# A change to a kernel

A Trainium2 kernel in raw Bass. Each change is traced through the code before it is run; then its result is given, and at the end why.

## The inputs

From the reference program:

~~~python
D_MODEL = 1024
BATCH = 1
SEQ = 256
DEPTH = 2
CHUNK = 64
D_A = D_MODEL // 2
S5_H = 16
S5_G = D_A // S5_H
S5_P = 64
DT_MIN = 1e-3
DT_MAX = 1e-1
D_B = D_MODEL - D_A
POOL_WINDOWS = (2, 4, 8, 16)
POOL_GROUPS = len(POOL_WINDOWS)
POOL_C = D_B // POOL_GROUPS
SB_HEADS = 16
SB_HEAD_DIM = D_MODEL // SB_HEADS
SB_BLOCK = 128
N_EXPERTS = 16
N_EXPERT_GROUPS = 4
EXPERTS_PER_GROUP = N_EXPERTS // N_EXPERT_GROUPS
TOP_K = 2
D_EXPERT = 512
PLE_DIM = 256
DEEPNORM_ALPHA = (2 * DEPTH) ** 0.25
DEEPNORM_BETA = (8 * DEPTH) ** -0.25
LN_EPS = 1e-5
N_EVEN = (DEPTH + 1) // 2
N_ODD = DEPTH // 2
F32 = jnp.float32
DEPTH_2 = 4
N_MIXERS = 3
N_CONV_LAYERS = (DEPTH_2 + 2) // 3
N_LRU_LAYERS = (DEPTH_2 + 1) // 3
N_MLA_LAYERS = DEPTH_2 // 3
CONV_WIDTH = 3
LRU_WIDTH = 1280
LRU_BLOCKS = 10
LRU_BLOCK_W = LRU_WIDTH // LRU_BLOCKS
LRU_CONV_WIDTH = 4
LRU_C = 8.0
MLA_HEADS = 8
Q_LORA_RANK = 384
KV_LORA_RANK = 256
QK_NOPE_DIM = 128
QK_ROPE_DIM = 64
V_HEAD_DIM = 128
Q_BLOCK = 128
def setup_inputs(seed=0):
    out = dict(first_inputs(seed))
    for name, value in second_inputs(seed + 1).items():
        if name != "x":
            out[name + "_2"] = value
    return out
def setup_inputs(seed=0):
    import zlib
    import numpy as np
    out = dict(_drawn_inputs(seed))
    spreads = {}
    factors = {'s5_lambda_re': 8.0,
     's5_c_im': 2.755,
     'lru_conv_b_2': 8.0,
     'lru_gate_a_b_2': 8.0,
     'lru_gate_x_b_2': 8.0,
     'mla_q_norm_2': 8.0,
     'mla_kv_norm_2': 8.0,
     'mla_qn_norm_2': 8.0,
     'mla_qr_norm_2': 8.0,
     'mla_kn_norm_2': 8.0,
     'mla_kr_norm_2': 8.0}
    for name, (base, spread) in spreads.items():
        noise = np.random.default_rng([zlib.crc32(name.encode()), seed]).standard_normal(out[name].shape)
        drawn = base * np.exp(spread * noise) if base else spread * noise
        out[name] = jnp.asarray(drawn.astype(out[name].dtype))
    for name, factor in factors.items():
        out[name] = (out[name] * factor).astype(out[name].dtype)
    return out
~~~

## The kernel

This version passes the check below. Parts that the changes do not touch are left out, as marked.

~~~python
import math
import concourse.bass as bass
import numpy as np
from concourse import mybir
from contextlib import ExitStack
from itertools import groupby
F32 = mybir.dt.float32
F32R = mybir.dt.float32r
BF16 = mybir.dt.bfloat16
I32 = mybir.dt.int32
ACT = mybir.ActivationFunctionType
ALU = mybir.AluOpType
AX = mybir.AxisListType
D = 1024
T = 256
P = 128
KC = D // P
TT = T // P
HALF = D // 2
BLOCKS_PER_TILE = 8
SLAB = 4
SLABS_PER_TILE = BLOCKS_PER_TILE // SLAB
TILE = BLOCKS_PER_TILE * P
RING = 6
LEAD = 4
N_EXPERTS = 16
GROUPS = 4
# ... lines 28 to 33 left out
D_FF = 2816
# ... lines 35 to 38 left out
LRU_CHUNKS = 10
SCRATCH = 13312
# ... lines 41 to 43 left out
STAGES = [("s5",), ("moe", 0), ("sb",), ("moe", 1), ("conv", 0), ("ffn", 0), ("lru",), ("ffn", 1),
# ... lines 45 to 62 left out
    starts, at = [], 0
# ... lines 64 to 69 left out
SIGNALS = {
# ... lines 71 to 82 left out
    "dve": ["step", "start lo", "x", "x_lo", "rms variance", "rstd", "rstd copy", "z", "variance", "c_lo",
            "h", "h_lo", "logits", "groups", "gates", "ple part", "order", "slots", "xg_lo", "y_lo",
            "log mag", "theta", "minus c_im", "rotated", "r", "scanned", "states", "pooled", "pooled lo", "pool out",
            "s5 y", "yg lo", "gated y",
            "k", "v copy", "softplus", "conv c", "conv h", "conv b", "conv out",
# ... lines 88 to 94 stand in the diff
        self.semaphores, self.known = semaphores, known
        self.new, self.count, self.last = {}, {}, None
    def __getitem__(self, name):
        return self.semaphores[name]
    def next(self, name, *index, tile=None):
        self.last = name
        self.count[name] = self.count.get(name, 0) + 1
        self.new[(name,) + index] = self.count[name]
        if tile is not None:
            self.new["tile", tile] = (name, self.count[name])
        return 1
    def at(self, name, *index):
        return self.known[(name,) + index] if self.known else 1
# ... lines 108 to 112 left out
def build(nc, dram, columns, stages, known):
    starts, n_tiles = stream_plan(stages)
    ctx = ExitStack()
    with ctx:
        def sb(name, shape, dtype=F32):
            return ctx.enter_context(nc.sbuf_tensor(name, shape, dtype))
        def sem(name):
            return ctx.enter_context(nc.semaphore(name))
        raw = sb("raw", [P, RING, TILE])
# ... lines 122 to 127 stand in the diff
        c_lo = sb("c_lo", [P, LRU_CHUNKS, T], F32R)
        p_hi = sb("p_hi", [P, 4, T], F32R)
        p_lo = sb("p_lo", [P, 4, T], F32R)
        rw = sb("rw", [P, KC, 2, N_EXPERTS], F32R)
        hidden_buf = sb("hidden_buf", [P, 8, T])
        h1n, silu_h, gated, h = (hidden_buf[:, 2 * i:2 * i + 2, :] for i in range(4))
# ... lines 134 to 137 left out
        var = sb("var", [P, T])
        tmp_r = sb("tmp_r", [P, T])
        tmp_n = sb("tmp_n", [P, T])
        ln_rows = sb("ln_rows", [P, 2, D])
        par = sb("par", [P, columns["total"]])
# ... lines 143 to 145 left out
        ones = sb("ones", [P, P])
        order = sb("order", [P, GROUPS], I32)
        with nc.sbuf_tensor("scr", [P, SCRATCH], F32) as scr:
# ... lines 149 to 154 left out
        psum = [ctx.enter_context(nc.psum_tensor(f"bank{i}", [P, 2 * T], F32)) for i in range(8)]
        Q, Y = psum[:4], psum[4:]
        raw_in = [sem(f"raw_in{i}") for i in range(RING)]
        hi_done = sem("hi_done")
        lo_done = sem("lo_done")
        xt_in = sem("xt_in")
        x_in = sem("x_in")
        par_in = sem("par_in")
        p_in = sem("p_in")
        pos_in = sem("pos_in")
        s5_in = sem("s5_in")
# ... lines 166 to 168 left out
        did = {who: Did({name: sem(f"{who}_{name.replace(' ', '_')}") for name in names},
                        known and known[who]) for who, names in SIGNALS.items()}
        pe_did, act_did, dve_did, pool_did = did["pe"], did["act"], did["dve"], did["pool"]
        def region(at, *shape):
            size = math.prod(shape)
            ap = scr[:, at:at + size]
            if len(shape) == 2:
# ... lines 176 to 181 stand in the diff
            return par[:, at:at + n]
        def pair(ap, i):
            return ap[:, 2 * i:2 * i + 2, :]
        def bank(b):
            return b[:, :].rearrange("p (a t) -> p a t", t=T)
# ... lines 187 to 205 left out
        act_at, dve_at, pe_at = Stream(), Stream(), Stream()
        def split_hi(act, tiles=2):
            for n in range(act_at.tile, min(act_at.tile + tiles, n_tiles)):
                act.wait_ge(raw_in[n % RING], 16 * (n // RING + 1))
                if n >= RING:
                    used, count = pe_did.tile(n - RING)
                    act.wait_ge(used, count)
                nc.scalar.activation(w_hi[:, n % RING, :], raw[:, n % RING, :], ACT.Copy).then_inc(hi_done, 1)
                act_at.tile = n + 1
        def split_lo(dve, tiles=2):
            for n in range(dve_at.tile, min(dve_at.tile + tiles, n_tiles)):
                dve.wait_ge(hi_done, n + 1)
                nc.vector.tensor_tensor(w_lo[:, n % RING, :], raw[:, n % RING, :],
                                        w_hi[:, n % RING, :].bitcast(F32), ALU.subtract).then_inc(lo_done, 1)
                dve_at.tile = n + 1
        def lead_of(st):
            return (starts + [n_tiles])[st] + LEAD
        def block_of(t, b):
            s = slice(b * P, (b + 1) * P)
            return w_hi[:, t % RING, s], w_lo[:, t % RING, s]
# ... lines 226 to 228 left out
        def three(out, hi, lo, xh, xl, start, stop, shared=False):
            nc.tensor.matmul(out, hi, xh, start=start, stop=False, skip_group_check=shared)
            nc.tensor.matmul(out, hi, xl, start=False, stop=False, skip_group_check=shared)
            return nc.tensor.matmul(out, lo, xh, start=False, stop=stop, skip_group_check=shared)
# ... lines 233 to 237 left out
        def next_block(pe):
            t, b = divmod(pe_at.block, BLOCKS_PER_TILE)
            if b == 0:
                pe.wait_ge(lo_done, t + 1)
            pe_at.block += 1
            return t, b
        def signal_product(last, result, t, b):
            tile = t if b == BLOCKS_PER_TILE - 1 else None
            if result:
                last.then_inc(pe_did[result[0]], pe_did.next(*result, tile=tile))
            elif tile is not None:
                last.then_inc(pe_did["tile"], pe_did.next("tile", tile=tile))
        def product(pe, n_out, ks, xh, xl, out, fill, ready=None):
# ... lines 251 to 266 left out
        def before(pe, b):
            for who, label in drained.pop(number(b), []):
                pe.wait_ge(did[who][label[0]], did[who].at(*label))
        def after(b, *users):
            drained[number(b)] = list(users)
# ... lines 272 to 278 left out
        def link(engine, who, ins):
            ins.then_inc(did[who]["step"], did[who].next("step"))
            engine.wait_ge(did[who]["step"], did[who].count["step"])
# ... lines 282 to 359 left out
        def close_dve(dve, st):
            assert dve_at.tile == min(lead_of(st + 1), n_tiles), (st, dve_at.tile)
            if stages[st][0] in LN_STAGES:
                for tt in range(TT):
                    for half in range(2):
                        dve.wait_ge(pe_did["y"], pe_did.at("y", st, tt, half))
                        part = x[:, tt, half_of(half)]
                        if stages[st][0] == "moe":
                            ins = nc.vector.tensor_tensor(part, part, Y[2 * tt + half][:, :], ALU.add)
                        else:
                            if st == 0 and tt + half == 0:
                                dve.wait_ge(x_in, 16)
                            ins = nc.vector.scalar_tensor_tensor(part, part, ALPHA, Y[2 * tt + half][:, :], ALU.mult, ALU.add)
# ... lines 373 to 417 left out
        def first_x_act(act):
            for i in range(4):
                nc.scalar.activation(pair(x_hi, i), pair(x_first, i), ACT.Copy).then_inc(
                    act_did["x_hi"], act_did.next("x_hi", -1, i))
# ... lines 422 to 430 left out
        def input_ready(pe, st, tiles=range(TT)):
            def ready(k):
                if st and kind(st) == "raw":
                    if k % 4 == 0:
                        for tt in tiles:
                            pe.wait_ge(dve_did["x_lo"], dve_did.at("x_lo", st - 1, tt, k // 4))
                elif k % 2 == 0:
                    pe.wait_ge(dve_did["x_lo"], dve_did.at("x_lo", st - 1, k // 2))
            return ready
# ... lines 440 to 653 left out
                    mm.then_inc(pe_did["ple"], pe_did.next("ple", st, tt, half, tile=n if tt == TT - 1 else None))
# ... lines 655 to 767 left out
        def router_act(act):
            nc.scalar.activation(rw[:, :, 0, :], column("router_w", 0, KC * N_EXPERTS).rearrange("p (k e) -> p k e", e=N_EXPERTS), ACT.Copy).then_inc(
                act_did["start hi"], act_did.next("start hi", "router"))
        def router_dve(dve):
            dve.wait_ge(act_did["start hi"], act_did.at("start hi", "router"))
            nc.vector.tensor_tensor(rw[:, :, 1, :], column("router_w", 0, KC * N_EXPERTS).rearrange("p (k e) -> p k e", e=N_EXPERTS),
                                    rw[:, :, 0, :].bitcast(F32), ALU.subtract).then_inc(dve_did["start lo"], dve_did.next("start lo", "router"))
# ... lines 775 to 822 left out
            def v(ins):
                link(dve, "dve", ins)
# ... lines 825 to 1096 left out
            def tt(out, a_, b_, op):
                link(dve, "dve", nc.vector.tensor_tensor(out, a_, b_, op))
# ... lines 1099 to 1358 left out
            def fill(name, g, f, first=False):
                b = psum[f % 8]
                product(pe, 2, KC, x_hi, x_lo, lambda n: (b, bank(b)[:, n, :]), lambda n: (name, st, g) if n else None,
                        input_ready(pe, st) if first else None)
                after(b, ("dve", (name, st, g)))
# ... lines 1364 to 1431 left out
            def v(ins):
                link(dve, "dve", ins)
# ... lines 1434 to 1449 left out
            def v(ins):
                link(dve, "dve", ins)
# ... lines 1452 to 1554 left out
        GROUPS_OF_HEADS = {"k0": (3, 2), "k1": (3, 2), "r": (0, 3), "n0": (0, 3), "n1": (0, 3), "v0": (3, 2), "v1": (3, 2)}
# ... lines 1556 to 1778 left out
        def mla_dve(dve, st):
            def v(ins):
                link(dve, "dve", ins)
# ... lines 1782 to 1841 left out
            def normed(g, rows, cols):
                for tt in range(TT):
                    dst = rows[:, tt, cols].rearrange("p (h d) -> p h d", d=ROPE if g == "r" else P)
                    r = head_stat(head_r, g, tt)
                    nc.vector.tensor_tensor(dst, heads_of(head_bank(g, tt), g), r.unsqueeze(2).to_broadcast([P, r.shape[1], dst.shape[2]]), ALU.mult).then_inc(
# ... lines 1847 to 1884 left out
        TILES_S, SPANS, SPAN = 16, 8, 32
        s5_u = region(0, 4, T)
        s5_v = region(1024, 4, T)
        s5_e = [region(2048 + 512 * i, TILES_S, SPAN) for i in range(2)]
        s5_f = [region(3072 + 512 * i, TILES_S, SPAN) for i in range(2)]
        s5_mag = region(4096, 2, 512)
# ... lines 1891 to 1893 left out
        two_tiles = lambda at, step: scr[:, at:at + 2 * step].rearrange("p (n a) -> p n a", n=2)[:, :, 0:512]
        s5_turned = [[two_tiles(11264, 512), two_tiles(12288, 512)], [two_tiles(1024, 512), two_tiles(4096, 1024)]]
        s5_tanh = region(7168, 4, T)
# ... lines 1897 to 1903 stand in the diff
        s5_dt, s5_m, s5_ang, s5_turns, s5_size, s5_sin, s5_cos, s5_tmp = (cols16(small, i) for i in range(8))
# ... lines 1905 to 1915 stand in the diff
                    pe.wait_ge(act_did["uv"], act_did.at("uv", st, p // 4))
                if p == 0:
                    pe.wait_ge(s5_in, 16)
                for s in (2 * p, 2 * p + 1):
                    b = Q[s % 4]
                    before(pe, b)
                    rows = slice(32 * (s % 4), 32 * (s % 4) + 32)
                    for part in range(2):
                        last = nc.tensor.matmul(bank(b)[:, part, :], s5_b[rows, s // 4, part, :], s5_u[rows, s // 4, :],
                                                start=True, stop=True, skip_group_check=True,
                                                tile_position=(32 * (s % 4), 0))
# ... lines 1927 to 1989 stand in the diff
                    last = nc.scalar.activation(c_hi[:, 4 + 2 * i + n, :], sums[n][:, 2 * i + n, :], ACT.Copy)
                last.then_inc(act_did["pooled hi"], act_did.next("pooled hi", st, i))
            act.wait_ge(pe_did["pooled"], pe_did.at("pooled", st, 1))
            for i in range(2):
# ... lines 1994 to 2006 stand in the diff
                    act_did["glu"], act_did.next("glu", st, i))
            for i in range(2):
                act.wait_ge(dve_did["gated y"], dve_did.at("gated y", st, i))
                nc.scalar.activation(pair(c_hi, i), pair(s5_out, i), ACT.Copy, scale=0.5).then_inc(
                    act_did["c_hi"], act_did.next("c_hi", st, i))
            split_hi(act, lead_of(st + 1) - act_at.tile)
        def complex_times(v, out, a_, b_, t, conjugate=False):
            tt = nc.vector.tensor_tensor
            tt(t[0], a_[0], b_[0], ALU.mult)
            tt(t[1], a_[1], b_[1], ALU.mult)
            tt(t[2], a_[0], b_[1], ALU.mult)
            v(tt(t[3], a_[1], b_[0], ALU.mult))
            tt(out[0], t[0], t[1], ALU.add if conjugate else ALU.subtract)
            v(tt(out[1], t[3], t[2], ALU.subtract if conjugate else ALU.add))
        lam_re, lam_im = column("lam_re", 0, 16), column("lam_im", 0, 16)
        tt, stt, ts = nc.vector.tensor_tensor, nc.vector.scalar_tensor_tensor, nc.vector.tensor_scalar
        s5_k = carry.rearrange("p (a to fr s) -> p a to fr s", a=2, to=2, fr=2)
        def s5_angles_dve(dve, st):
            def v(ins):
                link(dve, "dve", ins)
            dve.wait_ge(s5_par_in, 16)
            dve.wait_ge(act_did["dt"], act_did.at("dt", st))
            tt(s5_m, lam_re, s5_dt, ALU.mult).then_inc(dve_did["log mag"], dve_did.next("log mag", st))
# ... lines 2030 to 2035 left out
        def s5_powers_dve(dve, st):
            def v(ins):
                link(dve, "dve", ins)
# ... lines 2039 to 2041 left out
            dve.wait_ge(act_did["mag"], act_did.at("mag", st))
# ... lines 2043 to 2045 left out
            v(ts(s5_num, lb_re, -1.0, None, ALU.add))
            complex_times(v, (f_re, f_im), (s5_num, lb_im), (lam_re, lam_im), (s5_dt, s5_turns, s5_size, s5_tmp), conjugate=True)
            v(tt(f_re, f_re, s5_den, ALU.mult))
# ... lines 2049 to 2055 stand in the diff
            at = [t[:, 0:16 * n].rearrange("p (s j) -> p s j", j=n) for t in s5_t]
            complex_times(v, [e[:, :, m + 1:m + 1 + n] for e in s5_e], [e[:, :, 1:1 + n] for e in s5_e],
                          [e[:, :, m:m + 1].to_broadcast([P, TILES_S, n]) for e in s5_e], at)
# ... lines 2059 to 2089 stand in the diff
                    s = 2 * p + n
                    dve.wait_ge(pe_did["drive"], pe_did.at("drive", st, s))
                    drive = bank(Q[s % 4]).rearrange("p q (c j) -> p q c j", j=SPAN)
                    for out, f, in ((by_f, s5_f[0]), (by_fi, s5_f[1])):
                        last = tt(out[:, n, :].rearrange("p (q c j) -> p q c j", q=2, j=SPAN), drive,
# ... lines 2095 to 2109 stand in the diff
                    if c == SPANS - 1:
                        ins.then_inc(dve_did["scanned"], dve_did.next("scanned", st, half))
# ... lines 2112 to 2173 stand in the diff
                    dve_did["gated y"], dve_did.next("gated y", st, i))
            for i in range(2):
# ... lines 2176 to 2185 stand in the diff
                w, dst, g = 2 ** level, sums[level % 2], slice(level, 4)
                nc.gpsimd.tensor_copy(dst[:, g, 0:w], src[:, g, 0:w])
                v(nc.gpsimd.tensor_tensor(dst[:, g, w:], src[:, g, w:], src[:, g, 0:T - w], ALU.add))
                src = dst
            count = column("pool_count", 0, 64).rearrange("p (g t) -> p g t", t=16)
# ... lines 2191 to 2209 stand in the diff
            expert_at = {}
            for st, s in enumerate(stages):
                if s[0] == "moe":
                    n = starts[st] + MOE_FIRST
                    for u in range(N_EXPERTS + 1):
                        parts = [(u, part) for part in range(8)] if u < N_EXPERTS else []
# ... lines 2216 to 2218 left out
            sp.dma_start(x_first, dram["xt"]).then_inc(xt_in, 16)
            for n in range(n_tiles):
                if n >= RING:
                    sp.wait_ge(lo_done, n - RING + 1)
# ... lines 2223 to 2225 left out
                else:
                    if at == (0, 0):
                        sp.wait_ge(dve_did["order"], dve_did.at("order", st))
                        first = [sp.value_load(order[0:1, pos:pos + 1]) for pos in range(GROUPS)]
                    u, part = at
                    source = dram["stream"][bass.DynSlice(first[u // 4] + (starts[st] + MOE_FIRST + EXPERT_TILES * (u % 4) + part), 1)].rearrange("a p n -> (a p) n")
                sp.dma_start(raw[:, n % RING, :], source).then_inc(raw_in[n % RING], 16)
            for tt in range(TT):
                for half in range(2):
                    sp.wait_ge(dve_did["x"], dve_did.at("x", len(stages) - 1, tt, half))
                    sp.dma_start(dram["out"][:, tt, half_of(half)], x[:, tt, half_of(half)]).then_inc(out_done, 16)
# ... lines 2237 to 2256 stand in the diff
            act.dma_start(par[:, 0:early], dram["par"][:, 0:early]).then_inc(s5_par_in, 16)
# ... lines 2258 to 2272 stand in the diff
                    s5_act(act, st)
                if s[0] == "moe":
# ... lines 2275 to 2289 left out
        def _(dve):
# ... lines 2291 to 2306 stand in the diff
                    s5_dve(dve, st)
# ... lines 2308 to 2323 left out
        def _(pe):
            pe.wait_ge(pool_did["ones"], pool_did.at("ones"))
# ... lines 2326 to 2344 left out
def blocks(w):
    k, n = w.shape
    return w.reshape(k // P, P, n // P, P).transpose(2, 0, 1, 3).reshape(-1, P, P)
def chunks(v):
    return np.ascontiguousarray(v.reshape(-1, P).T)
def slabs(w):
    k, n = w.shape
    return w.reshape(k // P, P, n // P, P).transpose(0, 2, 1, 3).reshape(-1, P, P)
def ffn_slabs(w1, w3, w2, widths):
    out, at = [], 0
# ... lines 2355 to 2372 left out
    columns, at = {}, 0
# ... lines 2374 to 2378 left out
def kernel(**inputs):
# ... lines 2380 to 2383 left out
    par = np.zeros((P, columns["total"]), np.float32)
# ... lines 2385 to 2437 left out
    for stage in STAGES:
        kind = stage[0]
        if kind == "ffn":
            w = a["ffn_w_gu_2"][stage[1]]
            parts = ffn_slabs(w[:, :D_FF], w[:, D_FF:], a["ffn_w_down_2"][stage[1]], unit_widths())
        elif kind == "moe":
            proj, gate = a["ple_w_proj"][stage[1]], a["ple_w_gate"][stage[1]]
            parts = [slabs(proj[:, :HALF]), slabs(proj[:, HALF:]), slabs(gate[:, :HALF]), slabs(gate[:, HALF:])]
            for e in range(N_EXPERTS):
                w1, w3, w2 = (a[n][stage[1]][e] for n in ("moe_w1", "moe_w3", "moe_w2"))
# ... lines 2448 to 2455 stand in the diff
            parts = [blocks(w[:, :2 * D]), v, slabs(a["sb_w_out"][0])]
        elif kind == "conv":
            w = a["conv_w_in_2"][stage[1]].reshape(D, 3, 4, 2 * P)
            parts = [blocks(w[:, j, i]) for i in range(4) for j in (1, 2, 0)] + [slabs(a["conv_w_out_2"][stage[1]])]
        elif kind == "lru":
            w = blocks(a["lru_w_in_2"][0])
            inner = np.stack([a["lru_gate_a_w_2"][0].reshape(5, 2, P, P), a["lru_gate_x_w_2"][0].reshape(5, 2, P, P)], 1)
            parts = [w[80:], w[:16], inner.reshape(-1, P, P), w[16:80], slabs(a["lru_w_out_2"][0])]
        elif kind == "mla":
            w = a["mla_w_down_2"][0]
            q_rope, kv_ = np.concatenate([w[:, :384], w[:, 640:], w[:, 640:]], 1), w[:, 384:640]
            parts = []
# ... lines 2468 to 2477 left out
    _, n_tiles = stream_plan(STAGES)
# ... lines 2479 to 2493 left out
        dram = {name: nc.dram_tensor(f"in_{name}", v.shape, mybir.dt.from_np(v.dtype), kind="ExternalInput").ap()
                for name, v in arrays.items()}
        dram["out"] = nc.dram_tensor("out_x", (P, TT, D), F32, kind="ExternalOutput").ap()
        return nc, build(nc, dram, columns, STAGES, known)
    _, known = program(None)
# ... lines 2499 to 2502 left out
~~~

## The check

Each version is built for the chip and then run in the instruction-level simulator with its race detector on. The run must end, and the outputs must be finite and agree with the reference within bounds. A version can fail by a data race, a semaphore race, a deadlock, NaN or inf, wrong values, a read of memory that it has not written, or a refusal by the build. The simulator fills memory that was never written with NaN and refuses most reads of bytes that still belong to an earlier tile.

## Change 1, to the kernel above

~~~diff
--- before.py
+++ after.py
@@ -88,7 +88,7 @@
             "rec", "convolved", "gated", "inner lo", "gate", "half bias", "log a", "minus b2",
             "latent", "latent variance", "latent lo", "angle", "head variance", "normed", "rope",
             "turned copy", "minus max", "probabilities"],
-    "pool": ["step", "ones", "window sums", "states"],
+    "pool": ["step", "ones", "window sums"],
 }
 class Did:
     def __init__(self, semaphores, known):
@@ -122,6 +122,8 @@
         w_hi = sb("w_hi", [P, RING, TILE], F32R)
         w_lo = sb("w_lo", [P, RING, TILE], F32R)
         x = sb("x", [P, TT, D])
+        with nc.sbuf_tensor("x_room", [P, 2 * KC * T], F32) as x_room:
+            pass
         x_hi = sb("x_hi", [P, KC, T], F32R)
         x_lo = sb("x_lo", [P, KC, T], F32R)
         c_hi = sb("c_hi", [P, LRU_CHUNKS, T], F32R)
@@ -176,6 +178,8 @@
                 return ap.rearrange("p (a b) -> p a b", b=shape[1])
             if len(shape) == 3:
                 return ap.rearrange("p (a b c) -> p a b c", b=shape[1], c=shape[2])
+            if len(shape) == 4:
+                return ap.rearrange("p (a b c d) -> p a b c d", b=shape[1], c=shape[2], d=shape[3])
             return ap
         def column(name, i=0, n=1):
             at = columns[name] + i
@@ -1897,7 +1901,11 @@
         s5_out = region(8192, 4, T)
         sums = [hidden_buf[:, 0:4, :], hidden_buf[:, 4:8, :]]
         s5_r = scr[:, 7168:11264].rearrange("p (c q s j) -> p q s c j", c=SPANS, q=2, s=8)
-        s5_s = [[h1n, silu_h, gated, h], [region(11264 + 512 * i, 2, T) for i in range(4)]]
+        in_room = lambda at: x_room[:, at:at + 512].rearrange("p (a t) -> p a t", t=T)
+        s5_s = [[in_room(512 * i) for i in range(4)], [in_room(2048 + 512 * i) for i in range(4)],
+                [region(11264 + 512 * i, 2, T) for i in range(4)], [h1n, silu_h, gated, h]]
+        s5_moved = region(11264, 8, 2, 3, 8)
+        ple_raw = ln_rows[:, :, :].rearrange("p a d -> p (a d)")[:, 0:4 * T].rearrange("p (a t) -> p a t", t=T)
         spans = lambda ap: ap.rearrange("p s (c j) -> p s c j", j=SPAN)
         def cols16(buf, i, n=1):
             return buf[:, 16 * i:16 * (i + n)]
@@ -1905,11 +1913,14 @@
         lb_re, lb_im, s5_den, s5_num, f_re, f_im, s5_t2, e32_re, e32_im = (cols16(rstd, i) for i in range(9))
         minus_c_im = [tmp_r, tmp_n]
         carry = rstd[:, 192:256]
-        s5_y_bank = [Y[0], Q[0]]
+        S5_FILLS = (0, 2, 3, 1)
+        S5_POOL_TILES = (4, 14)
+        def s5_y_bank(c):
+            return (Y[0], Y[0], Q[0], Q[3])[c]
         def s5_pe(pe, st):
-            product(pe, 8, KC, x_hi, x_lo, lambda n: (Y[n // 2], bank(Y[n // 2])[:, n % 2, :]),
-                    lambda n: ("uv", st, n // 2) if n % 2 else None, input_ready(pe, st))
-            for f in range(4):
+            def fill(f):
+                product(pe, 2, KC, x_hi, x_lo, lambda n: (Y[f], bank(Y[f])[:, n, :]),
+                        lambda n: ("uv", st, f) if n else None, input_ready(pe, st) if f == 0 else None)
                 after(Y[f], ("act", ("uv", st, f)))
             def drive(p):
                 if p in (0, 4):
@@ -1927,63 +1938,95 @@
                     last.then_inc(pe_did["drive"], pe_did.next("drive", st, s))
                     after(b, ("dve", ("rotated", st, s)))
             def read_out(p):
-                b = s5_y_bank[p // 4]
-                if p % 4 == 0:
+                b = s5_y_bank(p // 2)
+                if p in (0, 4, 6):
                     before(pe, b)
                     if p == 0:
                         pe.wait_ge(dve_did["minus c_im"], dve_did.at("minus c_im", st))
                 pe.wait_ge(dve_did["states"], dve_did.at("states", st, p))
-                pe.wait_ge(pool_did["states"], pool_did.at("states", st, p))
                 for n in range(2):
                     s = 2 * p + n
                     rows = slice(32 * (s % 4), 32 * (s % 4) + 32)
                     minus = minus_c_im[s // 8][:, 32 * (s % 8):32 * (s % 8) + 32]
                     for q, c in enumerate((s5_c[0][:, s, :], s5_c[0][:, s, :], s5_c[1][:, s, :], minus)):
-                        last = nc.tensor.matmul(bank(b)[rows, p // 2 % 2, :], c, s5_s[p % 2][q][:, n, :],
+                        last = nc.tensor.matmul(bank(b)[rows, p // 2 % 2, :], c, s5_s[p % 4][q][:, n, :],
                                                 start=(q == 0), stop=(q == 3), skip_group_check=True,
                                                 tile_position=(0, 32 * (s % 4)))
                 last.then_inc(pe_did["read out"], pe_did.next("read out", st, p))
-            for p in range(6):
-                drive(p)
-            for n in range(4):
-                pe.wait_ge(dve_did["pooled lo"], dve_did.at("pooled lo", st, n // 2))
-                t, b = next_block(pe)
-                hi, lo = block_of(t, b)
-                if n % 2 == 0:
-                    before(pe, Y[2 + n // 2])
-                last = three(bank(Y[2 + n // 2])[:, n % 2, :], hi, lo, c_hi[:, 4 + n, :], c_lo[:, 4 + n, :], True, True)
-                if n % 2:
-                    last.then_inc(pe_did["pooled"], pe_did.next("pooled", st, n // 2))
-                    after(Y[2 + n // 2], ("dve", ("pool out", st, n // 2)))
-            for p in range(4):
-                read_out(p)
+            def pooled():
+                for n in range(4):
+                    pe.wait_ge(dve_did["pooled lo"], dve_did.at("pooled lo", st, n // 2))
+                    t, b = next_block(pe)
+                    hi, lo = block_of(t, b)
+                    if n % 2 == 0:
+                        before(pe, Y[2 + n // 2])
+                    last = three(bank(Y[2 + n // 2])[:, n % 2, :], hi, lo, c_hi[:, 4 + n, :], c_lo[:, 4 + n, :], True, True)
+                    if n % 2:
+                        last.then_inc(pe_did["pooled"], pe_did.next("pooled", st, n // 2))
+                        after(Y[2 + n // 2], ("dve", ("pool out", st, n // 2)))
+            def glu(ks):
+                for k in ks:
+                    if k in (0, 2, 3):
+                        pe.wait_ge(dve_did["yg lo"], dve_did.at("yg lo", st, k))
+                for n in range(4):
+                    b = Q[1 + n // 2]
+                    for k in ks:
+                        t, place = next_block(pe)
+                        hi, lo = block_of(t, place)
+                        if k == 0 and n % 2 == 0:
+                            before(pe, b)
+                        last = three(bank(b)[:, n % 2, :], hi, lo, c_hi[:, k, :], c_lo[:, k, :],
+                                     k == 0 and n % 2 == 0, k == 3, shared=True)
+                        signal_product(last, ("glu", st, n // 2) if k == 3 and n % 2 else None, t, place)
+            fill(0)
+            drive(0)
+            drive(1)
+            fill(2)
+            drive(2)
+            fill(3)
+            drive(3)
+            fill(1)
+            drive(4)
+            drive(5)
+            read_out(0)
+            read_out(1)
+            pooled()
+            read_out(2)
+            drive(6)
+            drive(7)
+            read_out(3)
             after(Y[0], ("dve", ("s5 y", st, 0)))
-            for p in range(6, 8):
-                drive(p)
             outer_pe(pe, st, range(4, KC), 4, 3)
+            glu((0, 1))
             for p in range(4, 8):
                 read_out(p)
-            after(Q[0], ("dve", ("s5 y", st, 1)))
-            product(pe, 4, 4, c_hi, c_lo, lambda n: (Q[1 + n // 2], bank(Q[1 + n // 2])[:, n % 2, :]),
-                    lambda n: ("glu", st, n // 2) if n % 2 else None,
-                    lambda k: pe.wait_ge(dve_did["yg lo"], dve_did.at("yg lo", st, k // 2)))
+            after(Q[0], ("dve", ("s5 y", st, 2)))
+            after(Q[3], ("dve", ("s5 y", st, 3)))
+            glu((2,))
+            glu((3,))
             for i in range(2):
                 after(Q[1 + i], ("act", ("glu", st, i)))
             outer_pe(pe, st, range(4), 4, 3)
         def s5_setup_act(act, st):
             act.wait_ge(s5_par_in, 16)
             nc.scalar.activation(s5_dt, column("log_dt", 0, 16), ACT.Exp).then_inc(act_did["dt"], act_did.next("dt", st))
+            act.wait_ge(xt_in, 16)
+            first_x_act(act)
             act.wait_ge(dve_did["log mag"], dve_did.at("log mag", st))
             nc.scalar.activation(s5_m, s5_m, ACT.Exp).then_inc(act_did["mag"], act_did.next("mag", st))
             act.wait_ge(dve_did["theta"], dve_did.at("theta", st))
             sine_act(act, s5_ang, s5_size, s5_sin, s5_cos, ("sine", st))
         def s5_act(act, st):
-            split_hi(act)
-            for f in range(4):
+            for f in S5_FILLS:
                 split_hi(act)
                 act.wait_ge(pe_did["uv"], pe_did.at("uv", st, f))
                 nc.scalar.activation(pair((s5_u, s5_v)[f // 2], f % 2), bank(Y[f]), ACT.Copy).then_inc(
                     act_did["uv"], act_did.next("uv", st, f))
+            split_hi(act)
+            act.wait_ge(par_in, 16)
+            router_act(act)
+            act.wait_ge(p_in, 16)
+            nc.scalar.activation(p_hi[:, :, :], ple_raw, ACT.Copy, scale=0.5).then_inc(act_did["start hi"], act_did.next("start hi", "p"))
             for i in range(2):
                 act.wait_ge(dve_did["pooled"], dve_did.at("pooled", st, 3))
                 for n in range(2):
@@ -1994,13 +2037,16 @@
                 act.wait_ge(dve_did["pool out"], dve_did.at("pool out", st, i))
                 nc.scalar.activation(pair(c_hi, 2 + i), pair(s5_v, i), ACT.Copy).then_inc(
                     act_did["c_hi"], act_did.next("c_hi", st, 2 + i))
-            for i in range(2):
-                if i:
-                    split_hi(act)
-                act.wait_ge(dve_did["s5 y"], dve_did.at("s5 y", st, i))
-                link(act, "act", nc.scalar.activation(pair(s5_u, i), pair(s5_u, i), ACT.Gelu_apprx_tanh))
-                nc.scalar.activation(pair(c_hi, i), pair(s5_u, i), ACT.Copy).then_inc(
-                    act_did["yg hi"], act_did.next("yg hi", st, i))
+            def gelu(c, n):
+                act.wait_ge(dve_did["s5 y"], dve_did.at("s5 y", st, c))
+                link(act, "act", nc.scalar.activation(s5_u[:, c:c + n, :], s5_u[:, c:c + n, :], ACT.Gelu_apprx_tanh))
+                nc.scalar.activation(c_hi[:, c:c + n, :], s5_u[:, c:c + n, :], ACT.Copy).then_inc(
+                    act_did["yg hi"], act_did.next("yg hi", st, c))
+            gelu(0, 2)
+            for _ in range(5):
+                split_hi(act, 1)
+            gelu(2, 1)
+            gelu(3, 1)
             for i in range(2):
                 act.wait_ge(pe_did["glu"], pe_did.at("glu", st, i))
                 nc.scalar.activation(pair(s5_tanh, i), bank(Q[1 + i]), ACT.Tanh, scale=0.5).then_inc(
@@ -2049,7 +2095,10 @@
             v(tt(f_im, f_im, s5_den, ALU.mult))
             nc.vector.tensor_copy(s5_e[0][:, :, 1], s5_cos)
             v(ts(s5_e[1][:, :, 1], s5_sin, -1.0, None, ALU.mult))
-            for m in (1, 2, 4, 8):
+            for m in (1, 2):
+                double(v, m)
+            split_lo(dve, 1)
+            for m in (4, 8):
                 double(v, m)
         def double(v, m):
             n = min(m, SPAN - 1 - m)
@@ -2059,31 +2108,13 @@
         def s5_dve(dve, st):
             def v(ins):
                 link(dve, "dve", ins)
-            split_lo(dve)
             double(v, 16)
-            complex_times(v, (e32_re, e32_im), [e[:, :, 16] for e in s5_e], [e[:, :, 16] for e in s5_e],
-                          (s5_dt, s5_turns, s5_size, s5_tmp))
+            split_lo(dve, 1)
             over_j = lambda ap: ap.unsqueeze(2).to_broadcast([P, TILES_S, SPAN])
             complex_times(v, s5_f, (over_j(f_re), over_j(f_im)), s5_e,
                           [t.rearrange("p (s j) -> p s j", j=SPAN) for t in s5_t])
+            split_lo(dve, 1)
             k = s5_k
-            by_half = lambda ap: ap.rearrange("p (a s) -> p a s", a=2)
-            for to, fr, e in ((0, 0, e32_re), (1, 1, e32_re), (0, 1, e32_im)):
-                last = tt(k[:, :, to, fr, :], by_half(e), by_half(s5_m), ALU.mult)
-            v(stt(k[:, :, 1, 0, :], by_half(e32_im), -1.0, by_half(s5_m), ALU.mult, ALU.mult))
-            split_lo(dve)
-            mag = s5_mag.rearrange("p a (q s j) -> p a q s j", q=2, s=8)
-            for half in range(2):
-                for q in range(2):
-                    last = nc.vector.tensor_copy(mag[:, half, q, :, :], s5_m[:, 8 * half:8 * half + 8].unsqueeze(2).to_broadcast([P, 8, SPAN]))
-            v(last)
-            v(nc.vector.memset(s5_mag.rearrange("p a (n j) -> p (a n) j", j=SPAN)[:, :, 0:1], 0.0))
-            dve.wait_ge(s5_in, 16)
-            for half in range(2):
-                last = ts(minus_c_im[half][:, :], scr[:, 6656 + 256 * half:6912 + 256 * half], -1.0, None, ALU.mult)
-            last.then_inc(dve_did["minus c_im"], dve_did.next("minus c_im", st))
-            split_lo(dve)
-            split_lo(dve)
             def rotate(p):
                 by_f, by_fi = s5_turned[p // 4]
                 for n in range(2):
@@ -2095,15 +2126,14 @@
                                   f[:, s, :].unsqueeze(1).unsqueeze(1).to_broadcast([P, 2, SPANS, SPAN]), ALU.mult)
                     last.then_inc(dve_did["rotated"], dve_did.next("rotated", st, s))
                 dve.wait_ge(dve_did["rotated"], dve_did.at("rotated", st, 2 * p + 1))
-                if p >= 4:
-                    dve.wait_ge(pool_did["states"], pool_did.at("states", st, p - 4))
                 tiles = slice(2 * (p % 4), 2 * (p % 4) + 2)
                 re, im = ([spans(by[:, :, T * part:T * part + T]) for by in (by_f, by_fi)] for part in range(2))
                 tt(s5_r[:, 0, tiles], re[0], im[1], ALU.subtract)
                 tt(s5_r[:, 1, tiles], im[0], re[1], ALU.add).then_inc(dve_did["r"], dve_did.next("r", st, p))
                 dve.wait_ge(dve_did["r"], dve_did.at("r", st, p))
             def scan(half):
-                moved = var[:, 0:32].rearrange("p (to fr s) -> p to fr s", to=2, fr=2)
+                of_span = s5_r.rearrange("p q s c j -> p q c s j")[:, :, :, :, 0]
+                v(nc.vector.tensor_copy(s5_moved[:, 1:, :, 2, :].rearrange("p c q s -> p q c s"), of_span[:, :, 1:, :]))
                 for c in range(SPANS):
                     flat = scr[:, 7168 + 512 * c:7168 + 512 * (c + 1)]
                     ins = nc.vector.tensor_tensor_scan(flat, s5_mag[:, half, :], flat, 0.0, ALU.mult, ALU.add)
@@ -2112,62 +2142,88 @@
                         dve.wait_ge(dve_did["scanned"], dve_did.at("scanned", st, half))
                     else:
                         v(ins)
-                        v(tt(moved, k[:, half], s5_r[:, :, :, c, SPAN - 1].unsqueeze(1).to_broadcast([P, 2, 2, 8]), ALU.mult))
-                        first = s5_r[:, :, :, c + 1, 0]
-                        v(tt(first, first, moved[:, :, 0, :], ALU.add))
-                        v(tt(first, first, moved[:, :, 1, :], ALU.add))
+                        moved = s5_moved[:, c + 1, :, :, :]
+                        v(tt(moved[:, :, 0:2, :], k[:, half], s5_r[:, :, :, c, SPAN - 1].unsqueeze(1).to_broadcast([P, 2, 2, 8]), ALU.mult))
+                        v(nc.vector.tensor_reduce(s5_r[:, :, :, c + 1, 0], moved.rearrange("p q f s -> p q s f"), AX.X, ALU.add))
             def states(p):
-                if p == 0:
+                if p == 3:
                     dve.wait_ge(act_did["pooled hi"], act_did.at("pooled hi", st, 1))
                     dve.wait_ge(dve_did["pooled lo"], dve_did.at("pooled lo", st, 1))
-                if p >= 2:
-                    dve.wait_ge(pe_did["read out"], pe_did.at("read out", st, p - 2))
+                if p >= 4:
+                    dve.wait_ge(pe_did["read out"], pe_did.at("read out", st, p - 4))
                 tiles = slice(2 * (p % 4), 2 * (p % 4) + 2)
                 er, ei = (e[:, 2 * p:2 * p + 2, :].unsqueeze(2).to_broadcast([P, 2, SPANS, SPAN]) for e in s5_e)
-                tt(spans(s5_s[p % 2][0]), s5_r[:, 0, tiles], er, ALU.mult)
-                tt(spans(s5_s[p % 2][1]), s5_r[:, 1, tiles], ei, ALU.mult).then_inc(
-                    dve_did["states"], dve_did.next("states", st, p))
-            def add_skip(i):
-                dve.wait_ge(pe_did["read out"], pe_did.at("read out", st, 4 * i + 3))
-                for c in (2 * i, 2 * i + 1):
-                    last = stt(s5_u[:, c, :], s5_u[:, c, :], column("s5_d", c), bank(s5_y_bank[i])[:, c % 2, :], ALU.mult, ALU.add)
-                last.then_inc(dve_did["s5 y"], dve_did.next("s5 y", st, i))
+                re, im = s5_r[:, 0, tiles], s5_r[:, 1, tiles]
+                for out, r, e in zip(s5_s[p % 4], (re, im, re, im), (er, ei, ei, er)):
+                    last = tt(spans(out), r, e, ALU.mult)
+                last.then_inc(dve_did["states"], dve_did.next("states", st, p))
+            def add_skip(c, n):
+                dve.wait_ge(pe_did["read out"], pe_did.at("read out", st, 2 * (c + n) - 1))
+                for c_ in range(c, c + n):
+                    last = stt(s5_u[:, c_, :], s5_u[:, c_, :], column("s5_d", c_), bank(s5_y_bank(c_))[:, c_ % 2, :], ALU.mult, ALU.add)
+                last.then_inc(dve_did["s5 y"], dve_did.next("s5 y", st, c))
+            def yg_lo(c, n):
+                dve.wait_ge(act_did["yg hi"], act_did.at("yg hi", st, c))
+                tt(c_lo[:, c:c + n, :], s5_u[:, c:c + n, :], c_hi[:, c:c + n, :].bitcast(F32), ALU.subtract).then_inc(
+                    dve_did["yg lo"], dve_did.next("yg lo", st, c))
             for p in range(4):
                 rotate(p)
+            complex_times(v, (e32_re, e32_im), [e[:, :, 16] for e in s5_e], [e[:, :, 16] for e in s5_e],
+                          (s5_dt, s5_turns, s5_size, s5_tmp))
+            by_half = lambda ap: ap.rearrange("p (a s) -> p a s", a=2)
+            for to, fr, e in ((0, 0, e32_re), (1, 1, e32_re), (0, 1, e32_im)):
+                last = tt(k[:, :, to, fr, :], by_half(e), by_half(s5_m), ALU.mult)
+            v(stt(k[:, :, 1, 0, :], by_half(e32_im), -1.0, by_half(s5_m), ALU.mult, ALU.mult))
+            mag = s5_mag.rearrange("p a (q s j) -> p a q s j", q=2, s=8)
+            for half in range(2):
+                for q in range(2):
+                    last = nc.vector.tensor_copy(mag[:, half, q, :, :], s5_m[:, 8 * half:8 * half + 8].unsqueeze(2).to_broadcast([P, 8, SPAN]))
+            v(last)
+            v(nc.vector.memset(s5_mag.rearrange("p a (n j) -> p (a n) j", j=SPAN)[:, :, 0:1], 0.0))
+            dve.wait_ge(s5_in, 16)
+            for half in range(2):
+                last = ts(minus_c_im[half][:, :], scr[:, 6656 + 256 * half:6912 + 256 * half], -1.0, None, ALU.mult)
+            last.then_inc(dve_did["minus c_im"], dve_did.next("minus c_im", st))
+            scan(0)
             dve.wait_ge(pool_did["window sums"], pool_did.at("window sums", st))
             for g in range(4):
                 w = 2 ** (g + 1)
                 stt(sums[g % 2][:, g, :], sums[g % 2][:, g, :], 1.0 / w, s5_v[:, g, :], ALU.mult, ALU.subtract).then_inc(
                     dve_did["pooled"], dve_did.next("pooled", st, g))
-            scan(0)
-            split_lo(dve)
+            states(0)
             for i in range(2):
                 dve.wait_ge(act_did["pooled hi"], act_did.at("pooled hi", st, i))
                 for n in range(2):
                     g = 2 * i + n
                     last = tt(c_lo[:, 4 + g, :], sums[n][:, g, :], c_hi[:, 4 + g, :].bitcast(F32), ALU.subtract)
                 last.then_inc(dve_did["pooled lo"], dve_did.next("pooled lo", st, i))
-            for p in range(4):
+            for p in range(1, 4):
                 states(p)
             for p in range(4, 8):
                 rotate(p)
+            dve.wait_ge(par_in, 16)
             for i in range(2):
                 dve.wait_ge(pe_did["pooled"], pe_did.at("pooled", st, i))
                 tt(pair(s5_v, i), bank(Y[2 + i]), over_tokens(column("pool_scale", 2 * i, 2)), ALU.mult).then_inc(
                     dve_did["pool out"], dve_did.next("pool out", st, i))
-            add_skip(0)
+            add_skip(0, 2)
             for i in range(2):
                 rest_of_c(dve, st, 2 + i, pair(s5_v, i))
+            yg_lo(0, 2)
             scan(1)
             for p in range(4, 8):
                 states(p)
-            split_lo(dve)
-            for i in range(2):
-                if i:
-                    add_skip(1)
-                dve.wait_ge(act_did["yg hi"], act_did.at("yg hi", st, i))
-                tt(pair(c_lo, i), pair(s5_u, i), pair(c_hi, i).bitcast(F32), ALU.subtract).then_inc(
-                    dve_did["yg lo"], dve_did.next("yg lo", st, i))
+            add_skip(2, 1)
+            dve.wait_ge(lo_done, S5_POOL_TILES[1])
+            dve_at.tile = S5_POOL_TILES[1]
+            split_lo(dve, 1)
+            yg_lo(2, 1)
+            dve.wait_ge(act_did["start hi"], act_did.at("start hi", "p"))
+            nc.vector.scalar_tensor_tensor(p_lo[:, :, :], ple_raw, 0.5, p_hi[:, :, :].bitcast(F32), ALU.mult, ALU.subtract).then_inc(
+                dve_did["start lo"], dve_did.next("start lo", "p"))
+            add_skip(3, 1)
+            yg_lo(3, 1)
+            split_lo(dve, 1)
             for i in range(2):
                 dve.wait_ge(act_did["glu"], act_did.at("glu", st, i))
                 stt(pair(s5_out, i), pair(s5_tanh, i), 1.0, pair(s5_u, i), ALU.add, ALU.mult).then_inc(
@@ -2176,10 +2232,20 @@
                 dve.wait_ge(act_did["c_hi"], act_did.at("c_hi", st, i))
                 stt(pair(c_lo, i), pair(s5_out, i), 0.5, pair(c_hi, i).bitcast(F32), ALU.mult, ALU.subtract).then_inc(
                     dve_did["c_lo"], dve_did.next("c_lo", st, i))
+            split_lo(dve, 1)
+            router_dve(dve)
             split_lo(dve, lead_of(st + 1) - dve_at.tile)
         def s5_pool(pool, st):
             def v(ins):
                 link(pool, "pool", ins)
+            def split_lo_pool(tiles):
+                for n in tiles:
+                    pool.wait_ge(hi_done, n + 1)
+                    nc.gpsimd.tensor_tensor(w_lo[:, n % RING, :], raw[:, n % RING, :], w_hi[:, n % RING, :].bitcast(F32),
+                                            ALU.subtract).then_inc(lo_done, 1)
+            first, end = S5_POOL_TILES
+            pool.wait_ge(lo_done, first)
+            split_lo_pool(range(first, first + 6))
             pool.wait_ge(act_did["uv"], act_did.at("uv", st, 3))
             src = s5_v
             for level in range(4):
@@ -2191,19 +2257,10 @@
             for g in range(4):
                 last = nc.gpsimd.tensor_tensor(sums[g % 2][:, g, 0:16], sums[g % 2][:, g, 0:16], count[:, g, :], ALU.mult)
             last.then_inc(pool_did["window sums"], pool_did.next("window sums", st))
-            for p in range(8):
-                if p % 4 == 0:
-                    pool.wait_ge(dve_did["scanned"], dve_did.at("scanned", st, p // 4))
-                if p == 0:
-                    pool.wait_ge(act_did["pooled hi"], act_did.at("pooled hi", st, 1))
-                    pool.wait_ge(dve_did["pooled lo"], dve_did.at("pooled lo", st, 1))
-                if p >= 2:
-                    pool.wait_ge(pe_did["read out"], pe_did.at("read out", st, p - 2))
-                tiles = slice(2 * (p % 4), 2 * (p % 4) + 2)
-                er, ei = (e[:, 2 * p:2 * p + 2, :].unsqueeze(2).to_broadcast([P, 2, SPANS, SPAN]) for e in s5_e)
-                nc.gpsimd.tensor_tensor(spans(s5_s[p % 2][2]), s5_r[:, 0, tiles], ei, ALU.mult)
-                nc.gpsimd.tensor_tensor(spans(s5_s[p % 2][3]), s5_r[:, 1, tiles], er, ALU.mult).then_inc(
-                    pool_did["states"], pool_did.next("states", st, p))
+            pool.dma_start(x[:, :, :], dram["x"]).then_inc(x_in, 16)
+            pool.wait_ge(dve_did["rotated"], dve_did.at("rotated", st, 8))
+            split_lo_pool(range(first + 6, end))
+            pool.wait_ge(dve_did["start lo"], dve_did.at("start lo", "p"))
         block = ctx.enter_context(nc.Block())
         @block.sync
         def _(sp):
@@ -2237,20 +2294,19 @@
             sp.wait_ge(out_done, 64)
         @block.gpsimd
         def _(pool):
-            pool.dma_start(region(0, 4, T), dram["ple"]).then_inc(p_in, 16)
             pool.dma_start(scr[:, 5120:7168], dram["s5"]).then_inc(s5_in, 16)
+            pool.dma_start(ple_raw, dram["ple"]).then_inc(p_in, 16)
             pool.dma_start(positions[:, :], dram["positions"]).then_inc(pos_in, 16)
             nc.gpsimd.memset(ones[:, :], 1.0).then_inc(pool_did["ones"], pool_did.next("ones"))
-            pool.dma_start(x[:, :, :], dram["x"]).then_inc(x_in, 16)
             rows = 0
             for st, s in enumerate(stages):
+                if s[0] == "s5":
+                    s5_pool(pool, st)
                 if s[0] in LN_STAGES:
                     if rows:
                         pool.wait_ge(dve_did["x"], dve_did.at("x", st - 1, TT - 1, 1))
                     pool.dma_start(ln_rows[:, :, :].rearrange("p a d -> p (a d)"), dram["ln"][rows:rows + 1, :].to_broadcast([P, 2 * D])).then_inc(ln_in, 16)
                     rows += 1
-                if s[0] == "s5":
-                    s5_pool(pool, st)
         @block.scalar
         def _(act):
             early = columns["mix_norm"]
@@ -2258,15 +2314,9 @@
             act.dma_start(par[:, early:], dram["par"][:, early:]).then_inc(par_in, 16)
             if stages[0][0] == "s5":
                 s5_setup_act(act, 0)
-            act.wait_ge(xt_in, 16)
-            first_x_act(act)
             split_hi(act)
             split_hi(act)
-            act.wait_ge(p_in, 16)
-            nc.scalar.activation(p_hi[:, :, :], region(0, 4, T), ACT.Copy, scale=0.5).then_inc(act_did["start hi"], act_did.next("start hi", "p"))
-            act.wait_ge(par_in, 16)
-            router_act(act)
-            act.wait_ge(dve_did["start lo"], dve_did.at("start lo", "p"))
+            split_hi(act)
             for st, s in enumerate(stages):
                 settle(act, "act")
                 if s[0] == "s5":
@@ -2291,16 +2341,10 @@
             if stages[0][0] == "s5":
                 s5_angles_dve(dve, 0)
             dve.wait_ge(xt_in, 16)
-            dve.wait_ge(par_in, 16)
             first_x_dve(dve)
+            split_lo(dve, 1)
             if stages[0][0] == "s5":
                 s5_powers_dve(dve, 0)
-            split_lo(dve)
-            split_lo(dve)
-            dve.wait_ge(act_did["start hi"], act_did.at("start hi", "p"))
-            nc.vector.scalar_tensor_tensor(p_lo[:, :, :], region(0, 4, T), 0.5, p_hi[:, :, :].bitcast(F32), ALU.mult, ALU.subtract).then_inc(
-                dve_did["start lo"], dve_did.next("start lo", "p"))
-            router_dve(dve)
             for st, s in enumerate(stages):
                 settle(dve, "dve")
                 if s[0] == "s5":
@@ -2448,8 +2492,10 @@
                 parts += [slabs(w1), slabs(w3), slabs(w2[:, :HALF]), slabs(w2[:, HALF:])]
         elif kind == "s5":
             w = a["ab_w_out"][0]
-            parts = [blocks(a["ab_w_in"][0])] + [blocks(w_) for w_ in a["pool_w"][0]]
-            parts += [slabs(w[512:]), blocks(a["s5_w_glu"][0]), slabs(w[:512])]
+            w_in = blocks(a["ab_w_in"][0]).reshape(4, 16, P, P)
+            glu = blocks(a["s5_w_glu"][0]).reshape(4, 4, P, P)
+            parts = [w_in[f] for f in (0, 2, 3, 1)] + [blocks(w_) for w_ in a["pool_w"][0]]
+            parts += [slabs(w[512:]), glu[:, :2].reshape(-1, P, P), glu[:, 2], glu[:, 3], slabs(w[:512])]
         elif kind == "sb":
             w = a["sb_w_qkv"][0]
             v = w[:, 2 * D:].reshape(KC, P, 2, 4, P).transpose(2, 0, 3, 1, 4).reshape(-1, P, P)
~~~

### Trace

1. Hunks in order.
- SIGNALS: pool loses "states".
- `x_room`: 4096 floats per partition, allocated and freed, then overlaid by `x_hi` and `x_lo`.
- `region` takes four dims.
- `s5_s` becomes four sets: two in `x_room`, one at scr 11264, one in `hidden_buf`. `s5_moved` and `ple_raw` (in `ln_rows`) are new.
- `s5_y_bank` becomes Y0, Y0, Q0, Q3.
- `s5_pe`: fills in order 0, 2, 3, 1 interleaved with drives; `glu` split by k.
- Act: setup, router and ple moved; `split_hi` calls recounted; gelu in three parts.
- DVE: fewer `split_lo`; scan uses `tensor_reduce`; all four state products on DVE.
- Pool: `split_lo_pool` for tiles 4 to 13, x DMA moved, states removed.
- Host: weight blocks reordered to match.

2. Weight layout. `w_in` is reshaped to (4, 16), so 64 blocks, tiles 0 to 7, two tiles per fill. The four `pool_w` blocks are 64 to 67. `slabs(w[512:])` is 512x1024, 32 blocks, 68 to 99. Then `glu[:, :2]` is 100 to 107, `glu[:, 2]` 108 to 111, `glu[:, 3]` 112 to 115, and `slabs(w[:512])` 116 to 147. The PE order is the fills, `pooled()`, `outer_pe`, `glu((0, 1))`, `glu((2,))`, `glu((3,))`, `outer_pe`. Within glu, n is outer and k inner, as in the array. The order agrees.

3. Who signals `lo_done`? DVE splits one tile after `first_x_dve` (0), one in powers (1), two in `s5_dve` (2, 3). Pool waits `lo_done` >= 4, does 4 to 9, later 10 to 13. DVE then waits 14 and sets `dve_at.tile` to 14. The two incrementers take turns behind waits, so each value has one meaning. No semaphore race here.

4. PSUM. `read_out(4)` and (5) use Q0 half 0, (6) and (7) use Q3 half 1, and `add_skip(2, 1)` reads `bank(Q0)[:, 0]` after read out 5 while PE fills Q3. Glu holds Q1 and Q2 open. Its n=0, k=0 start clears the bank's bits; n=1 begins without a start and overwrites where the bits are clear, which the Trainium skill's page "PSUM — Partial Sum Buffer" allows for disjoint columns. Clean.

5. Act's tile count. Setup is followed by three `split_hi(act)` of two tiles: 0 to 5. The loop `for f in S5_FILLS:` calls it before each uv:
- f=0 takes 6, 7 and waits for PE tiles 0, 1 (fill 0).
- f=2 takes 8, 9 and waits for tiles 2, 3 (fill 2).
- f=3 takes 10, 11 and waits for 4, 5 (fill 3).
- f=1 takes 12, 13 and waits for 6, 7 (fill 1).
None of these needs a later Act result: fill 2 is preceded by drives 0 and 1, which need uv 0, issued already; drives 2 and 3 need only uv 0 and DVE rotations. The loop completes.

6. The added `split_hi(act)` after the loop takes tiles 14 and 15. For n=14, n >= RING (6), so `used, count = pe_did.tile(n - RING)` is tile 8 and `act.wait_ge(used, count)` waits until PE has used all of it. Tile 8 holds blocks 64 to 71: four pool blocks and four of the first outer product. The tile is marked at its last block, so release cannot come before `pooled()` has passed. `outer_pe`'s body is left out, but PE calls it after `pooled()`.

7. What does `pooled()` need? Its first line is `pe.wait_ge(dve_did["pooled lo"], ...("pooled lo", st, n // 2))`. DVE makes that signal only after `dve.wait_ge(act_did["pooled hi"], ...)`. Act's "pooled hi" copies sit in `for i in range(2): act.wait_ge(dve_did["pooled"]...)`, which follows the added `split_hi(act)` in Act's stream. Act waits for PE's tile 8, PE waits for DVE's pooled lo, DVE waits for Act's pooled hi. The circle is closed.

8. Could the count be off by a tile pair? s5 is stage 0, starting at tile 0, and Pool's constant 4 agrees with DVE counting from 0. The `Stream` initial value is left out, but the earlier code's two setup calls, one in `s5_act` and four in its loop also gave 14 tiles, with no split before pooled hi. Tile 13 is the last one that can be split there. A second check: the later five single splits take 16 to 20; tile 20 needs tile 14 used (blocks 112 to 119), which needs glu k=3, hence yg lo 3, hence `gelu(3, 1)`, which Act issues after that loop. So the same excess blocks there too.

9. The overlay. `states(0)` writes `in_room`, the bytes of `x_hi`. The last reader is `fill(1)`. DVE's waits before it include drives up to 7 (issued before `fill(1)`), `s5_in`, and window sums, whose pool side waits for `lo_done` 4, `hi_done` up to 10 and uv 3, the third fill. No printed wait orders `fill(1)` before that write. It is separated by a long scan in time, but not by a semaphore. This is a possible data race, dependent on how the detector judges it.

10. `s5_moved` against `s5_s[2]`: scan(1) comes after `add_skip(0, 2)`, which waits for read out 3, so read out 2 is over. `states(3)` waits pooled hi and lo before taking `hidden_buf`. `pool_count` is now read by Pool without Act having waited `par_in`; whether that column lies in the early part is left out, so it stays open.

11. `ple_raw`: Act waits `p_in`, DVE waits start hi, and Pool waits start lo "p" before the ln DMA reuses `ln_rows`. Closed.

12. Weighing. The cycle of steps 6 and 7 is met on every schedule: Act stops at tile 14 before pooled hi, and PE never enters the pooled product. The unordered write of step 9 runs before the stall and might be reported instead, but it depends on the detector. The forecast is a deadlock, with the data race second.

Verdict before the run: it deadlocks (chance of passing: 4 in 100).

### Result

The version failed with a data race.

~~~text
RaceCondition: Single-core race (core 0)
READ(par) without proper synchronization with prior op WRITE(par) that updates par_in to 16, but this READ only waited on par_in >= 0. The prior op is SDMA packets on HWDGE queue of Activation (qActDynamicHW) engines 0,1,2,3,4,5,6,7,8,9,10,11,12,13,14,15 (#1 on engine 0).
Prior Instruction I-4113 : ACT DMACopy out=[dt.float32@par_set+49:[[1580, 128], [1, 1531]]] in=[dt.float32@in_par_set+49:[[1580, 128], [1, 1531]]] queue=qActDynamicHW mode=Copy oob_is_err=True cce_op=AluOpType.bypass single_packet=False ant_dge_precooked=True  update:S[par_in]+=16
Current Instruction I-4088 :  PL TensorTensor wait:S[pool_step]>=4 out=[dt.float32@hidden_buf_set:[[2048, 128], [1, 16]]] in=[dt.float32@hidden_buf_set:[[2048, 128], [1, 16]], dt.float32@par_set+265:[[1580, 128], [1, 16]]] op=AluOpType.mult 
~~~

## Trying a fix

Step 10 left this open: Pool's multiply (I-4088) reads par+265, inside I-4113's transfer starting at par+49, without par_in. Pool must wait for 16; Act's moved wait no longer protects it. Steps 6, 7 and 9 also hold: delete Act's split; make DVE wait for uv 1 before states(0).

~~~diff
--- before.py
+++ after.py
@@ -2023,5 +2023,4 @@
                 nc.scalar.activation(pair((s5_u, s5_v)[f // 2], f % 2), bank(Y[f]), ACT.Copy).then_inc(
                     act_did["uv"], act_did.next("uv", st, f))
-            split_hi(act)
             act.wait_ge(par_in, 16)
             router_act(act)
@@ -2191,4 +2190,5 @@
                 stt(sums[g % 2][:, g, :], sums[g % 2][:, g, :], 1.0 / w, s5_v[:, g, :], ALU.mult, ALU.subtract).then_inc(
                     dve_did["pooled"], dve_did.next("pooled", st, g))
+            dve.wait_ge(pe_did["uv"], pe_did.at("uv", st, 1))
             states(0)
             for i in range(2):
@@ -2255,4 +2255,5 @@
                 src = dst
             count = column("pool_count", 0, 64).rearrange("p (g t) -> p g t", t=16)
+            pool.wait_ge(par_in, 16)
             for g in range(4):
                 last = nc.gpsimd.tensor_tensor(sums[g % 2][:, g, 0:16], sums[g % 2][:, g, 0:16], count[:, g, :], ALU.mult)
~~~

Pool now reads the counts after par_in reaches 16. Act stops at tile 13 before pooled hi, and its five single splits become 14 to 18; tile 18 needs only tile 12, which glu((0, 1)) completes. The wait for uv 1 orders fill(1) before the x_room writes and adds no circle, since fill(1) precedes every read out. Buffers in left-out lines could still collide, so another hidden race is the main risk. Chance of passing: 77 in 100.

The patched version passed the check.

The pass confirms that the three hunks together clear the check. It does not prove the deleted split or the `uv` 1 wait separately, and the patched version was not run on a chip. By the code the patch cures the race, the circle and the unordered overlay write. Pool's window additions still run before its new wait. `states(0)` can no longer overlap `fill(1)`, while DVE's work after it already waited for pooled hi, which Act makes after `uv` 1; the deleted split gives up nothing, since it could not finish there.

## Why change 1 failed

Before the change, Act waited for `par_in` ahead of the stage loop, so Act's `uv` signals implied that the load had landed. DVE also waited for `par_in` before `first_x_dve`. PE's fills wait for `x_lo`, which by its name and place that helper signals (its body is left out), so they stood behind DVE's wait too. The change moves Act's wait behind the `S5_FILLS` loop and DVE's behind its last rotations, so neither stands before `uv` 3 any more, and Pool has no wait of its own.

The Trainium skill's page "DMA: Bandwidth & Descriptors" gives the rule: only the full completion count says that all data has landed. A chip could read wrong counts if the load landed late. Harm on a chip was not run.

The trace in hindsight. Step 10 had the place: "`pool_count` is now read by Pool without Act having waited `par_in`". It left the matter open because the column's position is not printed, and step 12 dropped it. The same diff adds `dve.wait_ge(par_in, 16)` before DVE reads `pool_scale`, a strong sign that pool columns load late.

Step 12 also ranked a stall above races that come earlier. Pool's multiply needs only `uv` 3, the third fill, while Act stalls at tile 14, after the fourth. The unordered read can therefore execute before the stall.

The cycle of steps 6 and 7 follows from the code, and the patched version splits only up to tile 13 before pooled hi. Step 9's unordered write was also real by the code, and the patched version waits for PE's `uv` 1 before `states(0)`. No run shows either fault by itself.

Step 8 missed an earlier stop: in Act's single splits, tile 19 needs tile 13, blocks 104 to 111, which needs `gelu(2, 1)`. That stop was not run.

To carry over. When waits for a load move later, list every engine that reads the loaded bytes and relied on one of them through a later signal, and check whether a remaining wait still orders the read. Rank a race whose access executes before a stall above the stall.
